# A change to a kernel

A Trainium2 kernel in raw Bass. Each change is traced through the code before it is run; then its result is given, and at the end why.

## The inputs

From the reference program:

~~~python
D_MODEL = 1024
BATCH = 1
SEQ = 1024
DEPTH = 2
N_MIXERS = 2
N_HEADS = 16
HEAD_DIM = D_MODEL // N_HEADS
Q_BLOCK = 128
SSM_GROUP = 16
N_GROUPS = D_MODEL // SSM_GROUP
SSM_STATE = 64
D_FF = 4 * D_MODEL
DT_MIN = 0.001
DT_MAX = 0.1
EPS = 1e-6
N_ATTN_LAYERS = (DEPTH + 1) // 2
N_SSM_LAYERS = DEPTH // 2
kernel_name = "fox_s5_interleaved_hybrid"
_drawn_inputs = setup_inputs
def setup_inputs(seed: int = 0) -> dict:
    key = jax.random.key(seed)
    ks = jax.random.split(key, 20)
    D, H, G, P, C = D_MODEL, N_HEADS, N_GROUPS, SSM_STATE, SSM_GROUP
    nA, nS = N_ATTN_LAYERS, N_SSM_LAYERS
    nrm = jax.random.normal
    x = nrm(ks[0], (BATCH, SEQ, D), jnp.float32)
    norm_mix_g = 1.0 + 0.02 * nrm(ks[1], (DEPTH, D), jnp.float32)
    norm_mlp_g = 1.0 + 0.02 * nrm(ks[2], (DEPTH, D), jnp.float32)
    attn_w_in = nrm(ks[3], (nA, D, 3 * D + H), jnp.float32) * D ** -0.5
    attn_b_f = jax.random.uniform(ks[4], (nA, H), jnp.float32, 1.0, 6.0)
    attn_q_g = 1.0 + 0.02 * nrm(ks[5], (nA, HEAD_DIM), jnp.float32)
    attn_k_g = 1.0 + 0.02 * nrm(ks[6], (nA, HEAD_DIM), jnp.float32)
    attn_w_out = nrm(ks[7], (nA, D, D), jnp.float32) * D ** -0.5
    ssm_w_in = nrm(ks[8], (nS, D, D), jnp.float32) * D ** -0.5
    ssm_a_re = -0.5 * (1.0 + 0.02 * nrm(ks[9], (nS, G, P), jnp.float32))
    ssm_a_im = jnp.broadcast_to(jnp.pi * jnp.arange(P, dtype=jnp.float32), (nS, G, P))
    ssm_b_re = nrm(ks[10], (nS, G, P, C), jnp.float32) * (2.0 * C) ** -0.5
    ssm_b_im = nrm(ks[11], (nS, G, P, C), jnp.float32) * (2.0 * C) ** -0.5
    ssm_c_re = nrm(ks[12], (nS, G, C, P), jnp.float32) * (2.0 * P) ** -0.5
    ssm_c_im = nrm(ks[13], (nS, G, C, P), jnp.float32) * (2.0 * P) ** -0.5
    ssm_log_dt = jax.random.uniform(ks[14], (nS, G), jnp.float32,
                                    math.log(DT_MIN), math.log(DT_MAX))
    ssm_d = nrm(ks[15], (nS, D), jnp.float32)
    ssm_w_glu = nrm(ks[16], (nS, D, 2 * D), jnp.float32) * D ** -0.5
    mlp_w1 = nrm(ks[17], (DEPTH, D, D_FF), jnp.float32) * D ** -0.5
    mlp_w2 = nrm(ks[18], (DEPTH, D_FF, D), jnp.float32) * D_FF ** -0.5
    return {"x": x, "norm_mix_g": norm_mix_g, "norm_mlp_g": norm_mlp_g,
            "attn_w_in": attn_w_in, "attn_b_f": attn_b_f, "attn_q_g": attn_q_g,
            "attn_k_g": attn_k_g, "attn_w_out": attn_w_out,
            "ssm_w_in": ssm_w_in, "ssm_a_re": ssm_a_re, "ssm_a_im": ssm_a_im,
            "ssm_b_re": ssm_b_re, "ssm_b_im": ssm_b_im, "ssm_c_re": ssm_c_re,
            "ssm_c_im": ssm_c_im, "ssm_log_dt": ssm_log_dt, "ssm_d": ssm_d,
            "ssm_w_glu": ssm_w_glu, "mlp_w1": mlp_w1, "mlp_w2": mlp_w2}
def setup_inputs(seed=0):
    import zlib
    import numpy as np
    out = dict(_drawn_inputs(seed))
    spreads = {}
    factors = {'norm_mix_g': 4.603,
     'attn_q_g': 8.0,
     'attn_k_g': 8.0,
     'ssm_a_re': 64.0,
     'ssm_a_im': 27.104,
     'ssm_b_re': 35.448,
     'ssm_b_im': 38.448,
     'ssm_c_re': 37.176,
     'ssm_c_im': 39.352,
     'ssm_log_dt': 33.6,
     'norm_mlp_g': 6.731}
    for name, (base, spread) in spreads.items():
        noise = np.random.default_rng([zlib.crc32(name.encode()), seed]).standard_normal(out[name].shape)
        drawn = base * np.exp(spread * noise) if base else spread * noise
        out[name] = __import__('jax').numpy.asarray(drawn.astype(out[name].dtype))
    for name, factor in factors.items():
        out[name] = (out[name] * factor).astype(out[name].dtype)
    return out
~~~

## The kernel

This version passes the check below. Parts that the changes do not touch are left out, as marked.

~~~python
from contextlib import ExitStack
import concourse.bass as bass
from concourse import mybir
F32 = mybir.dt.float32
F32R = mybir.dt.float32r
I32 = mybir.dt.int32
ALU = mybir.AluOpType
ACT = mybir.ActivationFunctionType
P = 128
T = 1024
D = 1024
KT = D // P
HALF = 512
# ... lines 14 to 18 left out
PANEL = 2048
PW = PANEL // KT
NG = 64
GC = 16
NS = 64
L = 8
NC = T // L
GP = NG // 2
TST = 4
BLK = KT
GB = NG // BLK
PB = GP // BLK
# ... lines 31 to 33 left out
N_OUT = D // PW
N_MLP = 2 * FF // PW
N_SIN = D // PW
N_GLU = 2 * D // PW
# ... lines 38 to 49 left out
PI = 3.141592653589793
ROUND = 12582912.0
def attention_order(first=False, last=False):
    after = {t: [] for t in range(24)}
    for m, t in enumerate((0, 1, 3, 4)):
        after[t].append(("S", 2, m))
# ... lines 56 to 77 stand in the diff
            t = TILES_BEFORE[u] + j
            order.append(("T", u, j))
            if t >= V_LAG or not first:
                order.append(("V", t - V_LAG, 0))
            order += after[t]
    if last:
        order += [("V", t, 0) for t in range(24 - V_LAG, 24)] + [("O", 1, 0)]
    return order
def attention_start():
    order = [("QK", 0, 0), ("V0", 0, 0)]
    for u in (0, 1):
        order += [(kind, u, m) for m in range(4) for kind in "SE"] + [("R", u, 0)]
# ... lines 90 to 97 left out
def build(nc, x, norm_mix_g, norm_mlp_g, attn_w_in, attn_b_f, attn_q_g, attn_k_g, attn_w_out, ssm_w_in,
          ssm_a_re, ssm_a_im, ssm_b_re, ssm_b_im, ssm_c_re, ssm_c_im, ssm_log_dt, ssm_d, ssm_w_glu,
          mlp_w1, mlp_w2, out):
    def scratch(name, shape, dt=F32):
        return nc.dram_tensor(name, shape, dt, kind="Internal").ap()
# ... lines 103 to 105 left out
    u_scr = scratch("u_scr", (P, NG * NC))
    y_scr = scratch("y_scr", (P, NG * NC))
    wst_scr = scratch("wst_scr", (2, P, GP * P))
    wo_scr = scratch("wo_scr", (2, P, GP * P))
    cs_scr = scratch("cs_scr", (2, P, GP * NC))
    kp_scr = scratch("kp_scr", (NG, GC, (2 * L - 1) * GC))
    tap_scr = scratch("tap_scr", (P, NG * P))
    ctx = ExitStack()
    with ctx:
        def sem(name):
            return ctx.enter_context(nc.semaphore(name))
        def sb(name, shape, dt=F32, stack=ctx):
            return stack.enter_context(nc.sbuf_tensor(name, shape, dt))
        ps = ctx.enter_context(nc.psum_tensor("ps", [P, 8, HALF], F32))
# ... lines 120 to 134 stand in the diff
            ei = sb("ei", [P, GP, NC], stack=st)
        w_hi = sb("w_hi", [P, 2, PANEL], F32R)
        w_lo = sb("w_lo", [P, 2, PANEL], F32R)
        ident = sb("ident", [P, P])
        ones = sb("ones", [P, P])
        headsum = sb("headsum", [P, P])
# ... lines 141 to 145 left out
        ab = sb("ab", [P, 7, GP])
# ... lines 147 to 150 left out
        w_lo8 = w_lo[:, :, :].rearrange("p s (k f) -> p s k f", k=KT)
        w_hi2 = w_hi[:, :, :].rearrange("p s (k f) -> p s k f", k=2)
        w_lo2 = w_lo[:, :, :].rearrange("p s (k f) -> p s k f", k=2)
        def phase():
            return ExitStack()
        with phase() as st:
# ... lines 157 to 169 stand in the diff
            sq = sb("sq", [P, 4, HALF], stack=st)
            rs = sb("rs", [P, T], stack=st)
            rinv = sb("rinv", [P, T], stack=st)
            hf = sb("hf", [P, 4, HALF], stack=st)
        with phase() as st:
            sqh = sb("sqh", [P, 4, HALF], stack=st)
# ... lines 176 to 178 left out
            vst = sb("vst", [P, 2, PW], stack=st)
            wf = sb("wf", [P, KT, NH], stack=st)
# ... lines 181 to 223 left out
        NORM = 2 * KT
        def tokens(buf, half, chunked):
            if not chunked:
                return buf[:, half * HALF:(half + 1) * HALF]
            return buf.rearrange("p (j s) -> p s j", s=L)[:, half * L // 2:(half + 1) * L // 2, :]
        def as_tokens(buf, chunked):
            return buf.rearrange("p (s j) -> p s j", j=NC) if chunked else buf
# ... lines 231 to 254 left out
        small_in = sem("small_in")
# ... lines 256 to 259 left out
        dm_ready = sem("dm_ready")
# ... lines 261 to 267 left out
        z_turned = sem("z_turned")
        z_copied = sem("z_copied")
        tst_out = [sem(f"tst_out{n}") for n in range(TST)]
        k_done = sem("k_done")
        k_copied = sem("k_copied")
        k_ready = sem("k_ready")
        zero_out = sem("zero_out")
        k_out = sem("k_out")
        wo_ready = sem("wo_ready")
        wo_out = sem("wo_out")
        phase_chain = sem("phase_chain")
        cs_ready = sem("cs_ready")
        cs_out = sem("cs_out")
# ... lines 281 to 283 left out
        sq_ready = sem("sq_ready")
        sq_added = sem("sq_added")
# ... lines 286 to 289 left out
        alo_ready = sem("alo_ready")
# ... lines 291 to 301 left out
        f_w = sem("f_w")
# ... lines 303 to 367 left out
        def cols(w, c0):
            return w.rearrange("(k p) f -> p k f", p=P)[:, :, bass.ds(c0, PW)]
        w_in, w_out_, w_sin, w_glu = attn_w_in[0], attn_w_out[0], ssm_w_in[0], ssm_w_glu[0]
        @block.sync
        def _(sp):
            def load(slot, m, src, first=False):
                if not first:
                    sp.wait_ge(lo_ready, 2 * m + slot - 1)
                dst = raw[:, slot, :]
                if len(src.shape) == 3:
                    dst = dst.rearrange("p (k f) -> p k f", k=src.shape[1])
                elif len(src.shape) == 4:
                    dst = dst.rearrange("p (k a f) -> p k a f", k=src.shape[1], a=src.shape[2])
                sp.dma_start(dst, src).then_inc(raw_in[slot], 16)
# ... lines 382 to 386 left out
            for n, b in enumerate((ssm_b_re, ssm_b_im)):
# ... lines 388 to 392 left out
                        .then_inc(x_in[s], 16)
            for n, c in enumerate((ssm_c_re, ssm_c_im)):
                for t in range(4):
                    for a in range(2):
                        sp.dma_start(ct[:, n, t, a * NS:(a + 1) * NS],
# ... lines 398 to 421 stand in the diff
            sp.wait_ge(k_out, 16 * L)
            sp.wait_ge(zero_out, 16)
            for s in range(L):
                sp.dma_start(tap_scr.rearrange("p (g w) -> p g w", w=P)[GC * s:GC * s + GC],
                             kp_scr[:, :, (L - 1 - s) * GC:(2 * L - 1 - s) * GC].rearrange("g c w -> c g w"))\
# ... lines 427 to 454 left out
            load(0, OUT0 // 2, cols(w_out_, 0))
            load(1, OUT0 // 2, cols(w_out_, PW))
            with sp.Fori(1, N_OUT // 2) as i:
                load(0, i + OUT0 // 2, cols(w_out_, i * (2 * PW)))
                load(1, i + OUT0 // 2, cols(w_out_, i * (2 * PW) + PW))
            def mlp_loads(layer, n0):
                with sp.Fori(0, N_MLP // 2) as i:
                    load(0, i + n0 // 2, cols(mlp_w1[layer], i * PW))
                    load(1, i + n0 // 2,
                         mlp_w2[layer].rearrange("(i k p) f -> i p k f", k=2, p=P)[bass.ds(i, 1)].squeeze(0))
            mlp_loads(0, MLP0)
            with sp.Fori(0, N_SIN // 2) as i:
                load(0, i + SIN0 // 2, cols(w_sin, i * (2 * PW)))
                load(1, i + SIN0 // 2, cols(w_sin, i * (2 * PW) + PW))
            def glu_load(slot, i):
                load(slot, i + GLU0 // 2, cols(w_glu, i * PW + slot * D))
            glu_load(0, 0)
            glu_load(1, 0)
            for done in tst_out:
                sp.wait_ge(done, 16 * (2 * GP // 4 // TST))
            sp.wait_ge(tap_out, 16 * L)
            sp.wait_ge(wo_out, 32)
            sp.wait_ge(cs_out, 32)
            def load_block(q, s):
                def load(buf, scr, done):
                    sp.dma_start(buf[:, s, :, :], scr.rearrange("a p f -> p a f")[:, :, bass.ds(q * (PB * P), PB * P)])\
                        .then_inc(done, 16)
                sp.dma_start(ub[:, s, :, :].rearrange("p g j -> p (g j)"), u_scr[:, bass.ds(q * (GB * NC), GB * NC)])\
                    .then_inc(drive_in[s], 16)
                load(wst, wst_scr, drive_in[s])
                load(cs, cs_scr, out_in[s])
                load(wo, wo_scr, out_in[s])
                sp.dma_start(tap[:, s, :], tap_scr[:, bass.ds(q * (GB * P), GB * P)]).then_inc(out_in[s], 16)
            def load_z(q):
                sp.wait_ge(y_out, 16 * q + 16)
                sp.wait_ge(z_lo, q + 1)
                for g in range(GB):
                    sp.dma_start(zt[g * GC:(g + 1) * GC, :].rearrange("c (s j) -> c s j", s=L),
                                 y_scr.rearrange("(s c) (g j) -> g c s j", c=GC, j=NC)[bass.ds(q * GB + g, 1)].squeeze(0))\
# ... lines 494 to 520 left out
        def _(pool):
# ... lines 522 to 527 left out
            pool.memset(ones[:, :], 1.0).then_inc(const_ready, 1)
            fill(pool.memset(headsum[:, :], 0.0), 2)
            fill(pool.memset(zero[:, :], 0.0), 3)
# ... lines 531 to 535 left out
            with nc.allow_non_contiguous_dma(reason="gains of a few KB"):
                for n, g in enumerate((norm_mix_g[0], norm_mix_g[1], norm_mlp_g[0], norm_mlp_g[1])):
                    pool.dma_start(gains[:, n, :], g.rearrange("(k p) -> p k", p=P)).then_inc(small_in, 16)
                for n, g in enumerate((attn_q_g, attn_k_g)):
                    for h in range(2):
                        pool.dma_start(qk_g[h * HD:(h + 1) * HD, n:n + 1],
                                       g[0].rearrange("(p a) -> p a", a=1)).then_inc(small_in, 16)
                pool.dma_start(fb[:, :], attn_b_f[0].rearrange("(h a) -> h a", a=1)).then_inc(small_in, 16)
            pool.dma_start(dm[96:P, :, :], ssm_d[0].rearrange("(o g c) -> o g c", o=1, c=GC)
                           .to_broadcast((32, NG, GC))).then_inc(dm_in, 16)
            pool.dma_start(kp_scr[:, :, 0:(L - 1) * GC],
                           zero[:, :].unsqueeze(1).to_broadcast((NG, GC, (L - 1) * GC))).then_inc(zero_out, 16)
            pool.wait_ge(dm_in, 16)
            pool.affine_select(out=dm[96:P, :, :], in_=dm[96:P, :, :], compare_op=ALU.is_equal, fill=0.0,
                               base=-GC, pattern=[[0, NG], [-1, GC]], channel_multiplier=1).then_inc(dm_ready, 1)
# ... lines 551 to 558 left out
            pool.wait_ge(dm_ready, 1)
            e_re = er[:, :, :]
            e_im = ei[:, :, :]
            chain(pool.memset(e_re[:, :, 0:1], 1.0))
            chain(pool.memset(e_im[:, :, 0:1], 0.0))
            for n in range(7):
                m = 1 << n
                if n > 0:
# ... lines 567 to 570 left out
                    product(ab[:, 5, :], sq_t[:, 2, :], sq_t[:, 2, :], ALU.add)
                pairs = min(GP, 2 * GP * GC // m)
                for g0 in range(0, GP, pairs):
# ... lines 574 to 584 left out
                    ins = pool.tensor_tensor(new_im, new_im, tp, ALU.add)
                    if n == 6 and g0 + pairs == GP:
                        ins.then_inc(cs_ready, 1)
                    else:
                        chain(ins)
            def norm_lo(n):
                for half in range(2):
                    for k in range(KT):
                        m = KT * half + k
                        mine = slice(half * HALF, (half + 1) * HALF)
                        pool.wait_ge(ahi_ready, NORM * n + m + 1)
                        pool.tensor_tensor(act_lo[:, k, mine], hf[:, m % 4, :], act_hi[:, k, mine].bitcast(F32),
# ... lines 597 to 602 stand in the diff
                for slot in range(2):
                    for g in range(4):
                        m, half = g // 2, g % 2
                        pool.wait_ge(qk_free, 8 * i + 4 * slot + g + 1 + 4)
                        pool.dma_start(qk_scr[bass.ds(i * (4 * P) + (2 * slot + m) * P, P),
                                              half * HALF:(half + 1) * HALF], stg[:, g % 2, :])\
                            .then_inc(stg_out[g % 2], 16)
            with pool.Fori(0, N_V // 2) as i:
                for slot in range(2):
                    for t in range(KT):
                        pool.wait_ge((v_copied_a, v_copied_d)[t % 2], 8 * i + 4 * slot + t // 2 + 1 + 2)
                        pool.dma_start(v_scr[t * P:(t + 1) * P, bass.ds(i * (2 * PW) + slot * PW, PW)],
# ... lines 615 to 630 left out
            def mlp_hidden(layer):
                pool.sem_inc(hidl_ready[layer], 1)
                with pool.Fori(0, N_MLP // 2) as i:
                    for g in range(5):
# ... lines 635 to 638 left out
                        if g > 0:
                            m, half = (g - 1) % 2, (g - 1) // 2
                            pool.wait_ge(hidh_ready[layer], 4 * i + g)
                            part = slice(half * HALF, (half + 1) * HALF)
# ... lines 643 to 648 left out
            with pool.Fori(0, N_SIN // 2) as i:
                for slot in range(2):
                    for m in range(2):
                        pool.wait_ge(u_free, 8 * i + (4 * slot + 2 * m + 2 + 4))
                        for g in range(GB):
                            pool.dma_start(
                                u_scr.rearrange("(s c) (g j) -> g c s j", c=GC, j=NC)
                                [bass.ds(i * (4 * GB) + ((2 * slot + m) * GB + g), 1)].squeeze(0),
                                ust[g * GC:(g + 1) * GC, :, :].rearrange("c h (s j) -> c (h s) j", j=NC))\
# ... lines 658 to 681 left out
        def _(act):
            def copy(dst, src):
                return act.activation(dst, src, ACT.Copy)
            def split_hi(slot, m):
                act.wait_ge(raw_in[slot], 16 * m + 16)
                copy(w_hi[:, slot, :], raw[:, slot, :]).then_inc(hi_ready, 1)
            act.sem_inc(x_copied, 4)
            with act.Fori(0, T // P // 2) as i:
                for s in (0, 1):
                    for b in range(2):
                        act.wait_ge(x_turned, 4 * i + 2 * s + b + 1)
                        copy(xT[:, 4 * b:4 * b + 4, bass.ds(i * (2 * P) + s * P, P)],
                             ps[:, 2 * s + b, :].rearrange("p (k t) -> p k t", k=4)).then_inc(x_copied, 1)
            act.wait_ge(par_turned, 1)
            copy(ab[:, 0:7, :], ps[:, 4, 0:7 * GP].rearrange("p (n g) -> p n g", g=GP)).then_inc(par_copied, 1)
            act.wait_ge(c_turned, 1)
# ... lines 698 to 712 stand in the diff
                    act.activation(as_tokens(sq[:, m % 4, :], chunked), tokens(xT[:, m % KT, :], m // KT, chunked),
                                   ACT.Square).then_inc(sq_ready, 1)
                def root(half):
                    act.wait_ge(sq_added, NORM * n + KT * (half + 1))
                    act.activation(rs[:, half * HALF:(half + 1) * HALF], ps[:, half, :], ACT.Sqrt,
                                   bias=eps_t[:, 0:1], scale=1.0 / D).then_inc(rs_ready, 1)
                def hi(m):
# ... lines 720 to 748 stand in the diff
                    split_hi(1 - slot, i + slot)
                    for g in range(5):
                        if g < 4:
                            act.wait_ge(qk_done, 8 * i + 4 * slot + g + 1)
                            act.activation(sqh[:, g, :], ps[:, g, :], ACT.Square).then_inc(qk_sq, 1)
# ... lines 754 to 758 left out
            for i in range(N_V // 2):
                for slot in range(2):
                    act.wait_ge(v_done, 16 * i + 8 * slot)
                    if i + slot < N_V // 2:
                        split_hi(1 - slot, N_QK // 2 + i + slot)
                    for t in range(0, KT, 2):
# ... lines 765 to 767 left out
                        copy(vst[:, 0, :], ps[:, t % 4, 0:PW]).then_inc(v_copied_a, 1)
            act.wait_ge(f_w, 16)
            act.wait_ge(f_zero, 2)
            copy(wf_hi[:, :, 0:NH], wf[:, :, :]).then_inc(f_hi, 1)
# ... lines 772 to 781 left out
            copy(mask[:, :], mask_f[:, :]).then_inc(mask_hi, 1)
            copy(ident_r[:, :], ident[:, :]).then_inc(mask_hi, 1)
            act.wait_ge(v_pad, 4)
            def attend(order, pair, parity):
                for kind, u, n in order:
                    if kind == "QK":
# ... lines 788 to 790 left out
                        copy(q_hi, q_raw).then_inc(qk_hi, 1)
                        copy(k_hi, k_raw).then_inc(qk_hi, 1)
                    elif kind in ("V0", "V1"):
# ... lines 794 to 797 left out
                        copy(v_hi[:, h, :, h * HD:(h + 1) * HD], v_raw[:, :, h * HD:(h + 1) * HD])\
# ... lines 799 to 805 left out
                    elif kind == "T":
# ... lines 807 to 809 left out
                        copy(pt_hi[:, t % T_SLOTS, first_col(u, n):HALF], ps[:, T_BANKS[t % T_SLOTS],
                                                                            first_col(u, n):HALF])\
                            .then_inc(pth_ready, 1)
                    elif kind == "O":
                        act.wait_ge(pv_done, pair(24, (0, 8, 24)[u + 1] + T_SLOTS))
                        copy(output_of(act_hi, u, pair), ps[:, V_BANK, :]).then_inc(ohi_ready, 1)
            attend(attention_start(), START, 0)
            attend(attention_order(first=True), FIRST, 0)
# ... lines 818 to 822 left out
            def proj_splits(panel0, count):
                with act.Fori(0, count // 2) as i:
                    act.wait_ge(oproj_done, 8 * i + 1)
                    split_hi(1, i + panel0 // 2)
                    act.wait_ge(oproj_done, 8 * i + 5)
                    split_hi(0, i + panel0 // 2 + 1)
            split_hi(0, OUT0 // 2)
            proj_splits(OUT0, N_OUT)
            def mlp(layer, panel0, last):
                act.sem_inc(up_free[layer], 4)
                def step(i, more):
                    act.wait_ge(down_done[layer], 16 * i + 1)
                    split_hi(1, i + panel0 // 2)
                    for g in range(5):
# ... lines 837 to 840 left out
                        if g > 0:
                            m, half = (g - 1) % 2, (g - 1) // 2
                            act.wait_ge(hsq_ready[layer], 4 * i + g)
                            act.wait_ge(down_done[layer], 16 * i + 1)
                            copy(hid_hi[:, m, half * HALF:(half + 1) * HALF], hsq[:, g - 1, :])\
                                .then_inc(hidh_ready[layer], 1)
                    if more:
                        split_hi(0, i + panel0 // 2 + 1)
# ... lines 849 to 856 left out
            norm(1)
            act.wait_ge(alo_ready, 2 * NORM)
            mlp(0, MLP0, last=False)
            act.wait_ge(down_free[0], 4 + 16 * N_MLP // 2)
            norm(2, chunked=True)
            act.wait_ge(alo_ready, 3 * NORM)
            act.sem_inc(u_free, 4)
            for i in range(N_SIN // 2):
                for slot in range(2):
                    split_hi(1 - slot, i + (SIN0 // 2 + slot))
                    for g in range(4):
# ... lines 868 to 870 left out
                        copy(ust[:, g % 2, :], ps[:, g, :]).then_inc(u_free, 1)
# ... lines 872 to 883 left out
            def hi_of_z(q):
                act.wait_ge(z_in, q * (16 * GB) + 16 * GB)
                copy(act_hi[:, bass.ds(q, 1), :].squeeze(1), zt[:, :]).then_inc(z_hi, 1)
# ... lines 887 to 894 left out
            with act.Fori(0, N_GLU // 2) as i:
                for slot in range(2):
                    if slot == 1:
                        act.wait_ge(glu_done, 8 * i + 4)
                    split_hi(1 - slot, i + (GLU0 // 2 + slot))
# ... lines 900 to 905 left out
            norm(3)
            act.wait_ge(alo_ready, 4 * NORM)
            mlp(1, MLP1, last=True)
            act.sem_inc(out_copied, 4)
            for i in range(T // P // 2):
                for s in (0, 1):
                    if i > 0:
                        act.wait_ge(y_stored[s], 16 * i)
                    for b in range(2):
                        act.wait_ge(out_turned, 4 * i + 2 * s + b + 1)
                        copy(os_[:, s, b * HALF:(b + 1) * HALF], ps[:, 2 * s + b, :]).then_inc(out_copied, 1)
        @block.tensor
        def _(pe):
# ... lines 919 to 922 left out
            def project(bank, slot, col, half):
                tok = slice(half * HALF, (half + 1) * HALF)
# ... lines 925 to 939 left out
            for n in range(7):
                last = pe.transpose(ps[:, 4, n * GP:(n + 1) * GP], r32[:, 2 + n, :], ident[0:GP, 0:GP])
            last.then_inc(par_turned, 1)
            pe.wait_ge(ct_in, 16 * 16)
            for a in range(2):
# ... lines 945 to 950 stand in the diff
                z = (zr, zi)[n // (GP // 4)]
                if n >= 2:
                    pe.wait_ge(z_copied, n - 1)
                for b in range(4):
                    last = pe.transpose(ps[:, (7, 4)[n % 2], b * P:(b + 1) * P],
                                        z[:, 4 * (n % (GP // 4)) + b, :, :].rearrange("p s c -> p (s c)"), ident[:, :])
                last.then_inc(z_turned, 1)
            pe.wait_ge(c_copied, 2)
            for a in range(2):
                rows = slice(a * NS, (a + 1) * NS)
                for g in range(GP):
                    dst = ps[:, 5 + a, g * GC:(g + 1) * GC]
                    pe.matmul(dst, zr[rows, g, :, :].rearrange("p s c -> p (s c)"), cc[rows, 0, g, :],
                              start=True, stop=False)
# ... lines 965 to 980 stand in the diff
                    pe.wait_ge(lo_ready, 2 * i + slot + 1)
                    for g in range(5):
                        if g < 4:
                            pe.wait_ge(qk_free, 8 * i + 4 * slot + g + 1)
                            if g == 1:
                                pe.wait_ge(rs_ready, 2)
                                second_half(0)
# ... lines 988 to 993 left out
            with pe.Fori(0, N_V // 2) as i:
                for slot in range(2):
                    pe.wait_ge(lo_ready, 2 * i + (N_QK + slot + 1))
                    for t in range(KT):
                        pe.wait_ge((v_copied_a, v_copied_d)[t % 2], 8 * i + 4 * slot + t // 2 + 1)
                        dst = ps[:, t % 4, 0:PW]
# ... lines 1000 to 1007 left out
            for half in range(2):
                tok = slice(half * HALF, (half + 1) * HALF)
                for k in range(KT):
                    last = times(ps[:, half, :], wf_hi[:, k, :], wf_lo[:, k, :], act_hi[:, k, tok],
# ... lines 1012 to 1057 left out
            attend(attention_order(first=True), FIRST, 0)
# ... lines 1059 to 1064 left out
            def project_panels(count, panel0, done, free, n=None):
                with pe.Fori(0, count // 2) as i:
                    for slot in range(2):
                        pe.wait_ge(lo_ready, 2 * i + (panel0 + slot + 1))
                        for g in range(4):
                            pe.wait_ge(free, 8 * i + 4 * slot + g + 1)
                            if g == 1 and n is not None:
                                second_half(n)
# ... lines 1073 to 1075 left out
            def mlp(layer, panel0):
                pe.sem_inc(down_done[layer], 1)
                with pe.Fori(0, N_MLP // 2) as i:
                    pe.wait_ge(lo_ready, 2 * i + (panel0 + 1))
                    for g in range(4):
                        pe.wait_ge(up_free[layer], 4 * i + g + 1)
                        if g == 2:
                            second_half(1 + 2 * layer)
                        project(g, 0, g % 2 * P, g // 2).then_inc(up_done[layer], 1)
                    pe.wait_ge(lo_ready, 2 * i + (panel0 + 2))
                    for half in range(2):
                        pe.wait_ge(hidl_ready[layer], 4 * i + (2 * half + 2 + 1))
                        tok = slice(half * HALF, (half + 1) * HALF)
                        for f in range(KT):
                            q = KT * half + f
                            pe.wait_ge(down_free[layer], 16 * i + q + 1)
                            for k in range(2):
                                last = times(ps[:, 4 + q % 4, :], w_hi2[:, 1, k, f * P:(f + 1) * P],
                                             w_lo2[:, 1, k, f * P:(f + 1) * P], hid_hi[:, k, tok],
                                             hid_lo[:, k, tok], k == 0, k == 1)
# ... lines 1096 to 1105 stand in the diff
            pe.sem_inc(y_done, 2)
            def drive(n, q, s):
                pe.wait_ge(drive_in[s], 32 * n + 32)
                pe.wait_ge(state_ready, 2 * q + 2)
                for c in range(PB):
                    for a in range(2):
# ... lines 1112 to 1140 left out
            pe.wait_ge(z_lo, BLK + 1)
            with pe.Fori(0, N_GLU // 2) as i:
                for slot in range(2):
                    pe.wait_ge(lo_ready, 2 * i + (GLU0 + slot + 1))
                    for g in range(4):
                        pe.wait_ge(glu_free, 4 * i + g + 1)
# ... lines 1147 to 1152 stand in the diff
            for i in range(T // P // 2):
                for s in (0, 1):
                    for b in range(2):
                        pe.wait_ge(out_copied, 4 * i + 2 * s + b + 1)
                        for k in range(4):
                            last = pe.transpose(ps[:, 2 * s + b, k * P:(k + 1) * P],
# ... lines 1159 to 1161 left out
        def _(dve):
# ... lines 1163 to 1181 left out
            def exp(dst, src, n, r, y, w):
                dst, src, n, r, y = (v[:, 0:w] for v in (dst, src, n, r, y))
                ts(src, src, 172.0, -172.0, ALU.min, ALU.max)
                ts(n, src, LOG2E, ROUND, ALU.mult, ALU.add)
                ts(n, n, ROUND, None, ALU.subtract)
                stt(r, n, -LN2[0], src, ALU.mult, ALU.add)
                stt(r, n, -LN2[1], r, ALU.mult, ALU.add)
                ts(y, r, EXP_POLY[0], None, ALU.mult)
                for c in EXP_POLY[1:] + (1.0,):
                    stt(y, y, c, r, ALU.add, ALU.mult)
                ts(y, y, 1.0, None, ALU.add)
                ts(r, n, 0.5, ROUND, ALU.mult, ALU.add)
                ts(r, r, ROUND, None, ALU.subtract)
                tt(n, n, r, ALU.subtract)
                ts(i32[:, 0, 0:w], r, 127.0, float(1 << 23), ALU.add, ALU.mult)
                ts(i32[:, 1, 0:w], n, 127.0, float(1 << 23), ALU.add, ALU.mult)
# ... lines 1198 to 1202 left out
            link(dve.tensor_copy(dt.rearrange("g (a p) -> g a p", a=2),
                                 t3[:, 0:2].unsqueeze(2).to_broadcast((GP, 2, NS))))
# ... lines 1205 to 1207 left out
            ts(t1, t0, 1.0 / (2.0 * PI), ROUND, ALU.mult, ALU.add)
            ts(t1, t1, ROUND, None, ALU.subtract)
            for c in TWO_PI:
                stt(t0, t1, -c, t0, ALU.mult, ALU.add)
            ts(t0, t0, 0.25, None, ALU.mult)
            tt(t1, t0, t0, ALU.mult)
            ts(t2, t1, SIN_POLY[0], SIN_POLY[1], ALU.mult, ALU.add)
            tt(t2, t2, t1, ALU.mult)
            ts(t2, t2, SIN_POLY[2], None, ALU.add)
            tt(t2, t2, t1, ALU.mult)
            stt(si, t2, 1.0, t0, ALU.add, ALU.mult)
            ts(t2, t1, COS_POLY[0], COS_POLY[1], ALU.mult, ALU.add)
            tt(t2, t2, t1, ALU.mult)
            ts(t2, t2, COS_POLY[2], None, ALU.add)
            tt(t2, t2, t1, ALU.mult)
            stt(co, t2, -0.5, t1, ALU.add, ALU.mult)
            for _ in range(2):
                tt(t2, si, si, ALU.mult)
                stt(si, co, 1.0, si, ALU.add, ALU.mult)
                ts(si, si, 2.0, None, ALU.mult)
                ts(co, t2, -2.0, None, ALU.mult)
            ts(co, co, 1.0, None, ALU.add)
# ... lines 1230 to 1234 left out
            tt(t1, t1, t2, ALU.add)
# ... lines 1236 to 1238 left out
            tt(t2, t2, t3, ALU.add)
# ... lines 1240 to 1256 left out
            over_c = lambda n: ab[:, n, :].unsqueeze(2).to_broadcast((P, GP, GC))
            tmp = pt[:, :, :]
            def cmul(o_re, o_im, a_re, a_im, b_re, b_im, last=None):
# ... lines 1260 to 1264 left out
                ins = dve.tensor_tensor(o_im, o_im, tmp, ALU.add)
# ... lines 1266 to 1271 left out
            cmul(zr[:, :, L - 1, :], zi[:, :, L - 1, :], b_re, b_im, over_c(2), over_c(3))
            for r in range(L - 2, -1, -1):
                cmul(zr[:, :, r, :], zi[:, :, r, :], zr[:, :, r + 1, :], zi[:, :, r + 1, :], over_c(0), over_c(1),
# ... lines 1275 to 1277 left out
            for s in range(L):
                c_re, c_ni = (cc[:, 0, :, :], cc[:, 1, :, :]) if s == 0 else (wr[:, :, s - 1, :], wi[:, :, s - 1, :])
                tt(tmp, c_ni, over_c(1), ALU.mult)
                tt(wr[:, :, s, :], c_re, over_c(0), ALU.mult)
                tt(wr[:, :, s, :], wr[:, :, s, :], tmp, ALU.add)
                tt(tmp, c_re, over_c(1), ALU.mult)
                tt(wi[:, :, s, :], c_ni, over_c(0), ALU.mult)
                ins = dve.tensor_tensor(wi[:, :, s, :], wi[:, :, s, :], tmp, ALU.subtract)
                if s < L - 1:
# ... lines 1287 to 1297 stand in the diff
                    .then_inc(lo_ready, 1)
# ... lines 1299 to 1304 stand in the diff
                    for k in range(KT):
                        m = KT * half + k
                        if m >= 4:
                            dve.wait_ge(alo_ready, NORM * n + m - 3)
                        dve.scalar_tensor_tensor(
# ... lines 1310 to 1320 stand in the diff
                for slot in range(2):
                    lo_of(1 - slot, i + slot)
                    for g in range(4):
                        n = 4 * slot + g
                        dve.wait_ge(qk_root, 8 * i + n + 1)
# ... lines 1326 to 1336 left out
            for i in range(N_V // 2):
                for slot in range(2):
                    if i + slot < N_V // 2:
                        lo_of(1 - slot, N_QK // 2 + i + slot)
                    for t in range(1, KT, 2):
# ... lines 1342 to 1344 left out
                        dve.tensor_copy(vst[:, 1, :], ps[:, t % 4, 0:PW]).then_inc(v_copied_d, 1)
# ... lines 1346 to 1357 left out
            dve.tensor_tensor_scan(fc[:, :], fone[:, :], fy[:, :], 0.0, ALU.mult, ALU.add).then_inc(f_min, 2)
# ... lines 1359 to 1366 left out
            def attend(order, pair, parity):
                for kind, u, n in order:
                    if kind == "QK":
                        nxt = 0 if pair is START else 1
                        for k, (d_, r_, h_) in enumerate(((q_lo, q_raw, q_hi), (k_lo, k_raw, k_hi))):
# ... lines 1372 to 1380 left out
                    elif kind == "S":
# ... lines 1382 to 1389 left out
                        dve.tensor_tensor_reduce(
                            prob_of(u, parity)[:, n, 0:keys], ps[:, 2 * (b % 2):2 * (b % 2) + 2, :]
                            .rearrange("p b k -> p (b k)")[:, 0:keys], cb[:, u % 2, 0:keys], 1.0, 3e38,
                            ALU.add, ALU.min, mx[:, b % 16:b % 16 + 1]).then_inc(s_biased, 1)
                    elif kind == "R":
# ... lines 1395 to 1410 left out
            attend(attention_order(first=True), FIRST, 0)
# ... lines 1412 to 1415 left out
            lo_of(0, OUT0 // 2)
            def added(done_, free, tile, g, bank, tok, n):
# ... lines 1418 to 1420 left out
                dve.tensor_tensor(dst, ps[:, bank, :], dst, ALU.add).then_inc(free, 1)
            dve.sem_inc(oproj_free, 4)
            with dve.Fori(0, N_OUT // 2) as i:
                for slot in range(2):
                    lo_of(1 - slot, i + (OUT0 // 2 + slot))
                    for g in range(4):
                        half = g % 2
                        added(oproj_done, oproj_free, 4 * i + (2 * slot + g // 2), g, g,
                              slice(half * HALF, (half + 1) * HALF), 8 * i + (4 * slot + g))
            dve.wait_ge(oproj_free, 4 + 4 * N_OUT)
            norm(1, 2)
            def mlp(layer, panel0, last):
                dve.sem_inc(down_free[layer], 4)
                def step(i, more):
                    lo_of(1, i + panel0 // 2)
                    for q in range(2 * KT):
                        half = q // KT
                        added(down_done[layer], down_free[layer], q % KT, q, 4 + q % 4,
                              slice(half * HALF, (half + 1) * HALF), 16 * i + q)
                        if q == 3 and more:
                            lo_of(0, i + (panel0 // 2 + 1))
# ... lines 1442 to 1450 left out
            norm(2, 1, chunked=True)
            with dve.Fori(0, N_SIN // 2) as i:
                for slot in range(2):
                    lo_of(1 - slot, i + (SIN0 // 2 + slot))
            dve.sem_inc(state_ready, 4)
            STEPS = 12
            def states(n, q, s):
# ... lines 1458 to 1471 left out
                step(dve.tensor_tensor(w_re, w_re, tmp, ALU.add))
# ... lines 1473 to 1476 left out
                step(dve.tensor_tensor_scan(w_re, d_, w_re, 0.0, ALU.mult, ALU.add))
                step(dve.tensor_tensor_scan(w_im, d_, w_im, 0.0, ALU.mult, ALU.add))
# ... lines 1479 to 1485 left out
                dve.tensor_tensor(x_im, x_im, tmp, ALU.add).then_inc(state_ready, 1)
# ... lines 1487 to 1492 left out
            with dve.Fori(0, N_GLU // 2) as i:
                for slot in range(2):
                    lo_of(1 - slot, i + (GLU0 // 2 + slot))
                for g in range(4):
                    m, half = g // 2, g % 2
# ... lines 1498 to 1500 left out
                    dve.tensor_tensor(gated[:, half, :], ps[:, g, :], sig[:, g, :], ALU.mult).then_inc(glu_free, 1)
                    dve.wait_ge(glu_free, n + 1 + 4)
                    dst = xT[:, bass.ds(2 * i + m, 1), :].squeeze(1).rearrange("p (j s) -> p s j", s=L)\
                        [:, half * L // 2:(half + 1) * L // 2, :]
                    dve.tensor_tensor(dst, gated[:, half, :].rearrange("p (s j) -> p s j", j=NC), dst, ALU.add)\
                        .then_inc(glu_added, 1)
            dve.wait_ge(glu_added, 2 * N_GLU + 1)
            norm(3, 3)
# ... lines 1509 to 1512 left out
def kernel(**inputs):
# ... lines 1514 to 1518 left out
    for name in INS:
        a = np.ascontiguousarray(inputs[name])
        arrays[f"in_{name}"] = a
        args.append(nc.dram_tensor(f"in_{name}", a.shape, mybir.dt.from_np(a.dtype), kind="ExternalInput").ap())
    args.append(nc.dram_tensor("out_0", (1, T, D), F32, kind="ExternalOutput").ap())
# ... lines 1524 to 1526 left out
~~~

## The check

Each version is built for the chip and then run in the instruction-level simulator with its race detector on. The run must end, and the outputs must be finite and agree with the reference within bounds. A version can fail by a data race, a semaphore race, a deadlock, NaN or inf, wrong values, a read of memory that it has not written, or a refusal by the build. The simulator fills memory that was never written with NaN and refuses most reads of bytes that still belong to an earlier tile.

## Change 1, to the kernel above

~~~diff
--- before.py
+++ after.py
@@ -56,22 +56,22 @@
         after[t + 1].append(("E", 2, m))
         after[t + 8].append(("S", 3, m))
         after[t + 9].append(("E", 3, m))
-    after[6].append(("R", 2, 0))
-    after[14].append(("R", 3, 0))
+    after[5].append(("R", 2, 0))
+    after[13].append(("R", 3, 0))
     after[3].append(("V1", 0, 0))
     after[9].append(("O", 0, 0))
     if not first:
         after[1].append(("O", -1, 0))
     if not last:
-        after[13].append(("QK", 0, 0))
+        after[14].append(("QK", 0, 0))
         after[18].append(("V0", 0, 0))
         for m in range(4):
             after[16 + m // 2].append(("S", 4, m))
             after[17 + m // 2].append(("E", 4, m))
             after[18 + m].append(("S", 5, m))
             after[19 + m].append(("E", 5, m))
-        after[19].append(("R", 4, 0))
-        after[23].append(("R", 5, 0))
+        after[18].append(("R", 4, 0))
+        after[22].append(("R", 5, 0))
     order = []
     for u in range(4):
         for j in range(key_tiles(u)):
@@ -120,15 +120,16 @@
         xT = sb("xT", [P, KT, T])
         with ExitStack() as st:
             xs = sb("xs", [P, 2, D], stack=st)
-            kall = sb("kall", [P, GP, 2, GC], stack=st)
-            dm = sb("dm", [P, NG, GC], stack=st)
             ct = sb("ct", [P, 2, 4, P], stack=st)
             tst = sb("tst", [P, TST, 4 * P], stack=st)
-            zero = sb("zero", [NG, (L - 1) * GC], stack=st)
             wr = sb("wr", [P, GP, L, GC], stack=st)
             wi = sb("wi", [P, GP, L, GC], stack=st)
         act_hi = sb("act_hi", [P, KT, T], F32R)
         act_lo = sb("act_lo", [P, KT, T], F32R)
+        with ExitStack() as st:
+            sb("slot0", [P, PANEL], stack=st)
+            kall = sb("kall", [P, GP, 2, GC], stack=st)
+            dm = sb("dm", [P, NG, GC], stack=st)
         raw = sb("raw", [P, 2, PANEL])
         with ExitStack() as st:
             er = sb("er", [P, GP, NC], stack=st)
@@ -157,13 +158,15 @@
             r32 = sb("r32", [GP, 22, P], stack=st)
             i32 = sb("i32", [GP, 2, P], I32, stack=st)
             ldt = sb("ldt", [GP, 2], stack=st)
-            zr = sb("zr", [P, GP, L, GC], stack=st)
-            zi = sb("zi", [P, GP, L, GC], stack=st)
             pt = sb("pt", [P, GP, GC], stack=st)
             ept = sb("ept", [P, 2 * GP * GC], stack=st)
             sq_t = sb("sq_t", [P, 3, GP], stack=st)
             bt = sb("bt", [P, 2, GP, GC], stack=st)
+            zero = sb("zero", [NG, (L - 1) * GC], stack=st)
+            sb("gap", [P, 302], stack=st)
             cc = sb("cc", [P, 2, GP, GC], stack=st)
+            zr = sb("zr", [P, GP, L, GC], stack=st)
+            zi = sb("zi", [P, GP, L, GC], stack=st)
         with phase() as st:
             os_ = sb("os", [P, 2, D], stack=st)
         with phase() as st:
@@ -398,24 +401,25 @@
                                      c[0].rearrange("(t g a) c p -> t a g c p", t=4, a=2)[t, a])\
                             .then_inc(ct_in, 16)
             load(0, 0, cols(w_in, 0), first=True)
-            load(1, 0, cols(w_in, PW), first=True)
             for n in range(2 * GP // 4):
                 a, b = n // (GP // 4), n % (GP // 4)
                 sp.wait_ge(z_copied, n + 1)
                 sp.dma_start(wst_scr[a][:, b * 4 * P:(b + 1) * 4 * P], tst[:, n % TST, :])\
                     .then_inc(tst_out[n % TST], 16)
+            sp.wait_ge(wo_ready, 1)
+            for a, w in enumerate((wr, wi)):
+                sp.dma_start(wo_scr[a], w[:, :, :, :].rearrange("p g s c -> p (g s c)")).then_inc(wo_out, 16)
+            sp.wait_ge(cs_ready, 1)
+            for a, e in enumerate((er, ei)):
+                sp.dma_start(cs_scr[a], e[:, :, :].rearrange("p g j -> p (g j)")).then_inc(cs_out, 16)
             sp.wait_ge(k_ready, 1)
             for r in range(L):
                 row = 2 * L - 2 - r
                 sp.dma_start(kp_scr[:, :, row * GC:(row + 1) * GC].rearrange("g c w -> c g w"),
                              kall[GC * r:GC * r + GC, :, :, :].rearrange("p g a c -> p (g a) c"))\
                     .then_inc(k_out, 16)
-            sp.wait_ge(wo_ready, 1)
-            for a, w in enumerate((wr, wi)):
-                sp.dma_start(wo_scr[a], w[:, :, :, :].rearrange("p g s c -> p (g s c)")).then_inc(wo_out, 16)
-            sp.wait_ge(cs_ready, 1)
-            for a, e in enumerate((er, ei)):
-                sp.dma_start(cs_scr[a], e[:, :, :].rearrange("p g j -> p (g j)")).then_inc(cs_out, 16)
+            sp.wait_ge(k_out, 16 * L)
+            load(1, 0, cols(w_in, PW), first=True)
             with sp.Fori(1, N_ATT // 2) as m:
                 load(0, m, cols(w_in, m * (2 * PW)))
                 load(1, m, cols(w_in, m * (2 * PW) + PW))
@@ -597,6 +601,7 @@
                                            ALU.subtract).then_inc(alo_ready, 1)
             norm_lo(0)
             pool.wait_ge(alo_ready, NORM)
+            pool.wait_ge(k_done, 1)
             pool.dma_start(wf[:, :, :], attn_w_in[0].rearrange("(k p) f -> p k f", p=P)[:, :, 3 * D:3 * D + NH])\
                 .then_inc(f_w, 16)
             with pool.Fori(0, N_QK // 2) as i:
@@ -698,15 +703,7 @@
             copy(cc[:, 0, :, :], ps[:, 5, :].rearrange("p (g c) -> p g c", c=GC)).then_inc(c_copied, 1)
             act.activation(cc[:, 1, :, :], ps[:, 6, :].rearrange("p (g c) -> p g c", c=GC), ACT.Copy,
                            scale=-1.0).then_inc(c_copied, 1)
-            for n in range(2 * GP // 4):
-                act.wait_ge(z_turned, n + 1)
-                if n >= TST:
-                    act.wait_ge(tst_out[n % TST], 16 * (n // TST))
-                copy(tst[:, n % TST, :], ps[:, (7, 4)[n % 2], :]).then_inc(z_copied, 1)
-            act.wait_ge(k_done, 1)
-            for a in range(2):
-                copy(kall[:, :, a, :], ps[:, 5 + a, :].rearrange("p (g c) -> p g c", c=GC)).then_inc(k_copied, 1)
-            def norm(n, chunked=False):
+            def norm_steps(n, chunked=False):
                 def square(m):
                     if m >= 4:
                         act.wait_ge(sq_added, NORM * n + m - 3)
@@ -720,29 +717,41 @@
                     act.wait_ge(hf_ready, NORM * n + m + 1)
                     copy(act_hi[:, m % KT, m // KT * HALF:(m // KT + 1) * HALF], hf[:, m % 4, :])\
                         .then_inc(ahi_ready, 1)
-                for m in range(KT + 3):
-                    square(m)
-                root(0)
-                for m in range(KT + 3, NORM):
-                    square(m)
-                if n == 0:
-                    for stored in tst_out:
-                        act.wait_ge(stored, 16 * (2 * GP // 4 // TST))
-                    act.wait_ge(k_out, 16 * L)
-                    act.wait_ge(wo_out, 32)
-                    act.wait_ge(zero_out, 16)
+                def sum_squares():
+                    for m in range(KT + 3):
+                        square(m)
+                    root(0)
+                    for m in range(KT + 3, NORM):
+                        square(m)
+                return sum_squares, root, hi
+            def norm(n, chunked=False):
+                sum_squares, root, hi = norm_steps(n, chunked)
+                sum_squares()
                 for m in range(NORM):
                     if m == 2:
                         root(1)
                     hi(m)
-            act.wait_ge(k_ready, 1)
-            act.wait_ge(cs_ready, 1)
             act.wait_ge(const_ready, 5)
-            act.wait_ge(small_in, 16 * 9)
             act.wait_ge(x_copied, 4 + 2 * KT)
-            norm(0)
-            act.wait_ge(cs_out, 32)
-            split_hi(0, 0)
+            sum_squares, root, hi = norm_steps(0)
+            sum_squares()
+            root(1)
+            for n in range(2 * GP // 4):
+                act.wait_ge(z_turned, n + 1)
+                if n >= TST:
+                    act.wait_ge(tst_out[n % TST], 16 * (n // TST))
+                copy(tst[:, n % TST, :], ps[:, (7, 4)[n % 2], :]).then_inc(z_copied, 1)
+            for stored in tst_out:
+                act.wait_ge(stored, 16 * (2 * GP // 4 // TST))
+            act.wait_ge(wo_out, 32)
+            for m in range(NORM):
+                if m == 4:
+                    act.wait_ge(cs_out, 32)
+                    split_hi(0, 0)
+                hi(m)
+            act.wait_ge(k_done, 1)
+            for a in range(2):
+                copy(kall[:, :, a, :], ps[:, 5 + a, :].rearrange("p (g c) -> p g c", c=GC)).then_inc(k_copied, 1)
             act.wait_ge(alo_ready, NORM)
             with act.Fori(0, N_QK // 2) as i:
                 for slot in range(2):
@@ -945,6 +954,16 @@
                 for t in range(4):
                     last = pe.transpose(ps[:, 5 + a, t * P:(t + 1) * P], ct[:, a, t, :], ident[:, :])
             last.then_inc(c_turned, 1)
+            def norm(n):
+                for m in range(NORM):
+                    pe.wait_ge(sq_ready, NORM * n + m + 1)
+                    pe.matmul(ps[:, m // KT, :], ones[:, :], sq[:, m % 4, :], start=(m % KT == 0),
+                              stop=(m % KT == KT - 1)).then_inc(sq_added, 1)
+            def first_half(n):
+                pe.wait_ge(alo_ready, NORM * n + KT)
+            def second_half(n):
+                pe.wait_ge(alo_ready, NORM * n + NORM)
+            norm(0)
             pe.wait_ge(z_ready, 1)
             pe.wait_ge(par_copied, 1)
             for n in range(2 * GP // 4):
@@ -965,16 +984,9 @@
                     last = pe.matmul(dst, zi[rows, g, :, :].rearrange("p s c -> p (s c)"), cc[rows, 1, g, :],
                                      start=False, stop=True)
             last.then_inc(k_done, 1)
-            def norm(n):
-                for m in range(NORM):
-                    pe.wait_ge(sq_ready, NORM * n + m + 1)
-                    pe.matmul(ps[:, m // KT, :], ones[:, :], sq[:, m % 4, :], start=(m % KT == 0),
-                              stop=(m % KT == KT - 1)).then_inc(sq_added, 1)
-                pe.wait_ge(alo_ready, NORM * n + KT)
-            def second_half(n):
-                pe.wait_ge(alo_ready, NORM * n + NORM)
+            pe.wait_ge(z_copied, 2 * GP // 4)
             pe.wait_ge(k_copied, 2)
-            norm(0)
+            first_half(0)
             pe.wait_ge(const_ready, 5)
             with pe.Fori(0, N_QK // 2) as i:
                 for slot in range(2):
@@ -1096,10 +1108,12 @@
                             last.then_inc(down_done[layer], 1)
             pe.wait_ge(oproj_free, 4 + 4 * N_OUT)
             norm(1)
+            first_half(1)
             pe.wait_ge(rs_ready, 4)
             mlp(0, MLP0)
             pe.wait_ge(down_free[0], 4 + 16 * N_MLP // 2)
             norm(2)
+            first_half(2)
             pe.wait_ge(rs_ready, 6)
             project_panels(N_SIN, SIN0, u_done, u_free, n=2)
             pe.wait_ge(u_free, 4 + 4 * N_SIN)
@@ -1147,6 +1161,7 @@
                         project(4 * slot + g, slot, g // 2 * P, g % 2).then_inc(glu_done, 1)
             pe.wait_ge(glu_free, 4 + 2 * N_GLU)
             norm(3)
+            first_half(3)
             pe.wait_ge(rs_ready, 8)
             mlp(1, MLP1)
             pe.wait_ge(down_free[1], 4 + 16 * N_MLP // 2)
@@ -1287,11 +1302,6 @@
                     link(ins)
                 else:
                     ins.then_inc(wo_ready, 1)
-            dve.wait_ge(k_copied, 2)
-            dve.wait_ge(dm_ready, 1)
-            dve.tensor_tensor(kall[96:P, :, :, :].rearrange("p g a c -> p (g a c)"),
-                              kall[96:P, :, :, :].rearrange("p g a c -> p (g a c)"),
-                              dm[96:P, :, :].rearrange("p g c -> p (g c)"), ALU.add).then_inc(k_ready, 1)
             def lo_of(slot, m):
                 dve.wait_ge(hi_ready, 2 * m + slot + 1)
                 dve.tensor_tensor(w_lo[:, slot, :], raw[:, slot, :], w_hi[:, slot, :].bitcast(F32), ALU.subtract)\
@@ -1299,6 +1309,8 @@
             def norm(n, gain, chunked=False):
                 for half in range(2):
                     mine = slice(half * HALF, (half + 1) * HALF)
+                    if n == 0 and half == 1:
+                        lo_of(0, 0)
                     dve.wait_ge(rs_ready, 2 * n + half + 1)
                     dve.reciprocal(rinv[:, mine], rs[:, mine]).then_inc(rinv_ready, 1)
                     dve.wait_ge(rinv_ready, 2 * n + half + 1)
@@ -1310,11 +1322,18 @@
                             out=as_tokens(hf[:, m % 4, :], chunked), in0=tokens(xT[:, k, :], half, chunked),
                             scalar=gains[:, gain, k:k + 1], in1=as_tokens(rinv[:, mine], chunked),
                             op0=ALU.mult, op1=ALU.mult).then_inc(hf_ready, 1)
+            dve.wait_ge(wo_ready, 1)
+            dve.wait_ge(cs_ready, 1)
+            dve.wait_ge(zero_out, 16)
             dve.wait_ge(small_in, 16 * 9)
             norm(0, 0)
             ts(qk_gain[:, 0:4], qk_g[:, 0:1].to_broadcast((P, 4)), -HD ** -0.5, None, ALU.mult)
             link(dve.tensor_copy(qk_gain[:, 4:8], qk_g[:, 1:2].to_broadcast((P, 4))))
-            lo_of(0, 0)
+            dve.wait_ge(k_copied, 2)
+            dve.wait_ge(dm_ready, 1)
+            dve.tensor_tensor(kall[96:P, :, :, :].rearrange("p g a c -> p (g a c)"),
+                              kall[96:P, :, :, :].rearrange("p g a c -> p (g a c)"),
+                              dm[96:P, :, :].rearrange("p g c -> p (g c)"), ALU.add).then_inc(k_ready, 1)
             dve.wait_ge(alo_ready, NORM)
             dve.sem_inc(qk_free, 4)
             def qk_panels(i):
~~~

### Trace

1. Hunks in order.
- `attention_order`: "R" one tile earlier (6→5, 14→13, 19→18, 23→22), next "QK" 13→14.
- Allocation: `kall`, `dm` leave the region under `act_hi`/`act_lo` and lie behind a `slot0` placeholder under `raw`; `zero` leaves too.
- Phase: `zero`, `gap` added; `cc`, `zr`, `zi` moved last.
- SP: `load(1, 0)` moved behind a new `k_out` wait; `wo_scr` and `cs_scr` stores before `kp_scr`.
- Pool: `k_done` wait before the `wf` DMA.
- ACT: `norm` split; squares and both roots for n=0 before the z copies, `split_hi(0, 0)` inside the hi loop, `kall` copies last.
- PE: `norm(0)` before the z transposes (banks 0, 1), `first_half` split off, `z_copied` wait added.
- DVE: `kall` addition after `norm(0)`; `lo_of(0, 0)` between halves; waits on `wo_ready`, `cs_ready`, `zero_out`.

2. Attention order. Loop entries are appended before R. E(2,m) stands at 1, 2, 4, 5, so R(2) at 5 follows E(2,3). E(3,m) is at 9, 10, 12, 13, R(3) at 13. E(4,m) is at 17, 17, 18, 18, R(4) at 18. E(5,m) is at 19..22, R(5) at 22. Each R still follows its last E. QK at 14 lies after S(3,3) at 12 and before S(4,0) at 16, so the current pair's scores are issued before q and k are replaced and the next scores come after. R(5) now precedes tile 23. Could it overwrite what tile 23 reads? S(5,m) already writes `prob_of(5, parity)` at 18..21, amid those tiles, so that buffer was already live alongside. The body of R and its waits are left out.

3. Bytes under `raw`. `slot0` is 2048 words, `kall` 32*2*16 = 1024, `dm` 64*16 = 1024: both fill slot 1 exactly. `load(0, 0)` touches only slot 0. `load(1, 0)` follows `sp.wait_ge(k_out, 16 * L)`; the stores follow `k_ready`, incremented by the addition that reads `dm`. All readers of slot 1 are finished before the load.

4. Bytes under `act_hi`/`act_lo`: `xs` 0–2047, `ct` 2048–3071, `tst` 3072–5119, `wr` 5120–9215, `wi` 9216–13311, out of 16384. The first `hi(0)` follows `x_copied` 20, `c_turned`, all `tst_out` at 64 and `wo_out` 32. Pool writes `act_lo` only after `ahi_ready`. The dropped `k_out` and `zero_out` waits guarded tensors that no longer lie here.

5. Phase bytes, in words, summed without padding: `r32` 0–2815, `i32` 2816–3071, `ldt` 3072–3073, `pt` to 3585, `ept` to 4609, `sq_t` to 4705, `bt` to 5729, `zero` to 5841, `gap` to 6143, `cc` from 6144, `zr` from 7168, `zi` to 15359. The norm phase is `sq` 0–2047, `rs` 2048–3071, `rinv` 3072–4095, `hf` 4096–6143. So norm tensors end below where `cc` begins, and PE may still read `cc`, `zr`, `zi` during the norm. Any padding between the small tensors would only push `cc` upward.

6. Does ACT write `sq` or `rs` too early, now that its `k_ready` and `cs_ready` waits are gone? They cover only `r32` and `i32`. ACT has passed `par_turned`, fired after PE's transposes of `r32[2..8]`. The exponent and sine work on DVE that uses `r32`/`i32` feeds those rows; later printed DVE work uses `ab`, `pt`, `bt`, `zr`, `zi`, `cc`, `wr`, `wi`. The DVE lines around the parameter signal are left out. Pool uses `ab`, `ept`, `sq_t`, which ACT's two buffers miss.

7. DVE writes `rinv` over `pt`/`ept` and `hf` over `ept`, `sq_t`, `bt`, `zero`. Before that stand `wo_ready` 1 (last reader of `pt`), `cs_ready` 1 (Pool's last product) and `zero_out` 16 (the DMA that reads `zero`). `small_in` 144 stays on DVE for `gains`; ACT's squares use none.

8. Next-phase writers. `wf` is the early one and its DMA now waits for `k_done`. `sqh` and `stg` belong to the QK loop, behind PE's k matmuls in PE's in-order stream. `qk_gain` is written by DVE before its `k_copied` wait. Is it over `cc` or `zr`? Its allocation is left out; whether it lies in the persistent group or the phase is not shown.

9. Weight region: `er` 32*128 = 4096 words is `w_hi`, `ei` is `w_lo`. `act.wait_ge(cs_out, 32)` precedes `split_hi(0, 0)`, and `lo_of(0, 0)` waits for `hi_ready` 1, so both stores are complete before either overwrite.

10. PSUM. PE `norm(0)` writes banks 0 and 1; it starts on `sq_ready` 1, after ACT's `x_copied` 20, so the x banks are read out. ACT's earlier `const_ready` 5 covers `ones` and `eps_t` through that same semaphore. `root(0)` reads bank 0 after `sq_added` 8, while PE writes bank 1. z transposes use banks 7 and 4: n=0 bank 7; n=1 bank 4 after `par_copied`; n=2 waits `z_copied` 1; n=15 waits 14. k matmuls use 5 and 6 after `c_copied` 2, while ACT may read 4 or 7. The Trainium skill's PSUM page makes bank and quadrant the collision unit, so these pairs are apart. Before QK, PE waits `z_copied` 16 and `k_copied` 2, freeing 4..7. Bank 0 is rewritten after `alo_ready` 8, which implies root(0) finished; bank 1 after `rs_ready` 2.

11. Deadlock, walked. ACT squares 0..3 run; square 4 waits `sq_added` 1, given by PE, whose `norm(0)` precedes `z_ready`. The roots need `sq_added` 8 and 16. z copies need DVE's z work and SP's stores; n=4 waits `tst_out[0]` 16, which SP issues after `z_copied` 1. Behind those stores on SP, `wo_out` needs DVE's `wo_ready`. DVE half 0: `hf` 0..3, then m=4 waits `alo_ready` 1 and m=7 waits 4. ACT gives `hi(0..3)`, Pool gives `alo_ready` 1..4, so DVE finishes half 0.

12. ACT at m=4 waits `cs_out` 32; SP reaches those stores before its `k_ready` wait, and `cs_ready` comes from Pool's work before `norm_lo`. `split_hi(0, 0)` needs `raw_in[0]` 16, loaded early. Then DVE's `lo_of(0, 0)` passes, half 1 starts with `rs_ready` 2, and m=15 waits `alo_ready` 12, which ACT's `hi(11)` and Pool supply.

13. The k tail: PE reaches `k_done` without needing the norm's hi part. ACT copies `kall` after `hi(15)`; DVE adds after `k_copied` 2; SP stores, then loads slot 1; ACT's `split_hi(1, 0)` waits `raw_in[1]` 16. Nothing in that chain waits on QK. Pool's `k_done` wait sits after `norm_lo(0)`, so it cannot hold up `alo_ready`. No cycle remains.

14. Counts and later norms. `lo_of(0, 0)` is still called once, so `lo_ready` keeps its sequence; `hi_ready` likewise. PE calls `first_half(1)`, `(2)`, `(3)` directly after `norm(n)`, as the old body did. The other engines' `norm(1..3)` keep their order. `k_out` is waited on at its full 128 both times.

15. Space: the phase grows by 112 + 302 = 414 words, 1656 bytes, before any padding, while the region under the activations stays at its 16384-word maximum. The phase's competitors and small persistent tensors are left out, so the total cannot be formed.

16. Weighing: the riskiest accesses are ACT's early `sq` write over `r32` and PE's late reads of `zr`/`cc` beside the norm buffers. `par_turned` covers the first as far as printed, the 6144-word boundary and the `k_done` waits the second. Left open are the place of `qk_gain`, R's body and the space total; no printed line turns any into a fault. The forecast is that the version passes.

Verdict before the run: it passes the check (chance of passing: 82 in 100).

### Result

The version passed the check.

## Why change 1 passed

A near version failed with a data race:

~~~text
RaceCondition: Single-core race (core 0)
WRITE(wf) without proper synchronization with prior op READ(cc) which is PE instruction #161, but this WRITE is only synchronized with PE instructions through #159. The current op is SDMA packets on SWDGE queue 0 (qPoolDynamic) engines 0,1,2,3,4,5,6,7,8,9,10,11,12,13,14,15 (#11 on engine 0).
Prior Instruction I-3408 :  PE Matmult out=[dt.float32@ps_set+2560:[[4096, 128], [1, 16]]] in=[dt.float32@cc_set+512:[[1024, 64], [1, 16]], dt.float32@zi_set:[[4096, 64], [1, 128]]] start_tensor_calc=False stop_tensor_calc=True tile_size=(64, 128) tile_position=(0, 0) 
[cut]
~~~

From that version to this one:

~~~diff
--- before.py
+++ after.py
@@ -602,4 +602,5 @@
             norm_lo(0)
             pool.wait_ge(alo_ready, NORM)
+            pool.wait_ge(k_done, 1)
             pool.dma_start(wf[:, :, :], attn_w_in[0].rearrange("(k p) f -> p k f", p=P)[:, :, 3 * D:3 * D + NH])\
                 .then_inc(f_w, 16)
~~~

The move breaks an ordering that used to come for free. In the kernel before the change, ACT ran `act.wait_ge(k_done, 1)` and `act.wait_ge(k_ready, 1)` before `norm(0)`, so `alo_ready` at `NORM` implied that PE had finished the k matmuls. Now ACT's `hi` loop runs before its `k_done` wait, so `alo_ready` 16 can be reached while PE still reads `cc`, `zr` and `zi`.

Pool's `wf` DMA is a next-phase write into bytes that `cc` holds. The message names the pair: `WRITE(wf)` by the SWDGE queue against `READ(cc)` by PE #161. That matmul writes `ps` at 2560 = 5 * 512, bank 5, with `zi` and `cc` at +512, so it is the first `start=False` k matmul. The DMA was ordered only through PE #159, likely the last z transpose, whose chain ACT follows before `hi(0)`.

The one line that differs, `pool.wait_ge(k_done, 1)`, closes it: `last.then_inc(k_done, 1)` sits on the final k matmul, and the Trainium skill's TensorE page says matmuls complete in program order. The deciding rule, that a write into reused bytes must be ordered after every earlier reader, comes from the message. The version with the wait passed in the simulator; a chip is not run.

The trace in hindsight. The forecast was right. Step 8 decided it: it names `wf` as the early next-phase writer and closes it with the `k_done` wait. Step 5 gives the map that keeps the norm buffers off `cc`: `hf` ends at 6143, `cc` starts no lower than 6144. Step 13 shows the wait cannot block `alo_ready`. Steps 2, 6, 8 and 15 leaned on left-out lines: the body of "R", the DVE parameter signal, the place of `qk_gain` and the space total. The pass settles that the build finds room and that the checker sees no race from the others in this run.

To carry over. When a phase's last reader is moved later past a step whose semaphore used to imply it, list each next-phase writer into those bytes, DMAs included, and check that its wait still covers that reader's completion.
